# A change to a kernel

A Trainium2 kernel in Tile. Each change is traced through the code before it is run; then its result is given, and at the end why.

## The inputs

From the reference program:

~~~python
D_MODEL = 1024
BATCH = 1
SEQ = 1024
DEPTH = 1
D_CONV = D_MODEL // 2
D_POOL = D_MODEL // 2
D_SC = D_MODEL // 2
CONV_A_K = 31
SC_K = 3
POOL_WINDOWS = (2, 4, 8, 16)
N_POOL_GROUPS = len(POOL_WINDOWS)
POOL_GROUP_DIM = D_POOL // N_POOL_GROUPS
POOL_OUT_DIM = D_MODEL // N_POOL_GROUPS
MAX_WINDOW = max(POOL_WINDOWS)
N_BRANCH = 3
PROJ_SPLITS = (D_CONV, 2 * D_CONV, 2 * D_CONV + D_POOL, 2 * D_CONV + D_POOL + D_SC,
               2 * D_CONV + D_POOL + 2 * D_SC, 2 * D_CONV + D_POOL + 3 * D_SC)
D_IN_PROJ = 2 * D_CONV + D_POOL + 3 * D_SC + N_BRANCH * D_MODEL
N_MEM = 256
XATTN_HEADS = 4
XATTN_HEAD_DIM = D_MODEL // XATTN_HEADS
MOE_GROUPS = 4
EXPERTS_PER_GROUP = 4
N_EXPERTS = MOE_GROUPS * EXPERTS_PER_GROUP
EXPERT_TOP_K = 2
D_EXPERT = D_MODEL // 4
EPS = 1e-6
kernel_name = "hybrid_gated_conv_pool_shortconv_hiermoe"
~~~

The reference program's inputs, by name, type and shape:

~~~text
x: float32 [1, 1024, 1024]
mem: float32 [1, 256, 1024]
norm_mix_g: float32 [1, 1024]
w_in: float32 [1, 1024, 6144]
conv_a_w: float32 [1, 31, 512]
conv_a_b: float32 [1, 512]
ln_a_g: float32 [1, 512]
ln_a_b: float32 [1, 512]
w_a_out: float32 [1, 512, 1024]
w_pool_grp: float32 [1, 4, 128, 256]
pool_scale: float32 [1, 1024]
conv_c_w: float32 [1, 3, 512]
w_c_out: float32 [1, 512, 1024]
w_o: float32 [1, 1024, 1024]
norm_x_g: float32 [1, 1024]
norm_mem_g: float32 [1, 1024]
w_xq: float32 [1, 1024, 1024]
w_xkv: float32 [1, 1024, 2048]
w_xo: float32 [1, 1024, 1024]
norm_ffn_g: float32 [1, 1024]
w_rg: float32 [1, 1024, 4]
b_rg: float32 [1, 4]
w_re: float32 [1, 1024, 16]
b_re: float32 [1, 16]
w_e_gate: float32 [1, 16, 1024, 256]
w_e_up: float32 [1, 16, 1024, 256]
w_e_down: float32 [1, 16, 256, 1024]
norm_f_g: float32 [1024]
~~~

## The kernel

This version passes the check below. Parts that the changes do not touch are left out, as marked.

~~~python
from contextlib import ExitStack
import concourse.bass as bass
import concourse.tile as tile
from concourse import mybir
from concourse.bass import ds
from concourse.masks import make_identity
from concourse._compat import with_exitstack
F32 = mybir.dt.float32
F32R = mybir.dt.float32r
I32 = mybir.dt.int32
AF = mybir.ActivationFunctionType
OP = mybir.AluOpType
AX = mybir.AxisListType
PSUM = bass.MemoryType.PSUM
DRAM = bass.MemoryType.DRAM
P = 128
D = 1024
S = 1024
KD = D // P
NT = S // P
NMEM = 256
NH = 4
NE = 16
# ... lines 24 to 27 left out
BIG = 1e30
YBLK = NE * P
NBLK = S // P
CW = {}
_off = 0
for _n, _w in (("conv_w", 4 * TAPS), ("conv_b", 4), ("ln_g", 4), ("ln_b", 4), ("pool_s", 8),
               ("conv_c", 12), ("gx", 8), ("gf", 8), ("cinv", 64)):
# ... lines 35 to 37 left out
class Split:
    def __init__(self, hi, lo):
        self.hi = hi
        self.lo = lo
    def __getitem__(self, i):
        return Split(self.hi[i], self.lo[i])
def mm3(nc, outs, lhs, rhs, first, last):
    for o, r in zip(outs, rhs):
        nc.tensor.matmul(o, lhsT=lhs.hi, rhs=r.hi, start=first, stop=False)
    for o, r in zip(outs, rhs):
        nc.tensor.matmul(o, lhsT=lhs.hi, rhs=r.lo, start=False, stop=False)
    for o, r in zip(outs, rhs):
        nc.tensor.matmul(o, lhsT=lhs.lo, rhs=r.hi, start=False, stop=last)
class Stream:
    def __init__(self, nc, raw_pool, raw_tag, rings, items, queue):
        self.nc = nc
        self.raw_pool = raw_pool
# ... lines 55 to 60 stand in the diff
        self.got = {}
        self.n_dma = 0
        self.n_split = 0
    def load_to(self, n):
        n = min(n, len(self.items))
        while self.n_dma < n:
            i = self.n_dma
            src = self.items[i][0]
            r = self.raw_pool.tile([P, D], F32, tag=self.raw_tag, bufs=self.raw_bufs, name=f"raw{i}")
            r = r[:, :src.shape[1]]
            self.queue.dma_start(r, src)
            self.raw[i] = r
            self.n_dma += 1
    def split_to(self, n):
        n = min(n, len(self.items))
        self.load_to(n)
# ... lines 77 to 83 stand in the diff
            w = raw.shape[1]
            hi = hi[:, :w]
            lo = lo[:, :w]
            g = self.items[i][1]
            if g is None:
                nc.scalar.copy(hi, raw)
                nc.vector.tensor_tensor(lo, raw, hi.bitcast(F32), op=OP.subtract)
            else:
                nc.scalar.activation(hi, raw, AF.Copy, scale=g)
                nc.vector.scalar_tensor_tensor(lo, raw, g, hi.bitcast(F32), op0=OP.mult, op1=OP.subtract)
            self.got[i] = Split(hi, lo)
            self.n_split += 1
    def get(self, i):
        self.split_to(i + 1)
        return self.got[i]
@with_exitstack
def kernel_body(ctx: ExitStack, tc: tile.TileContext, x, mem, rows, cols, w_in, w_ac,
                             w_pool, w_o, w_qT, w_kv, w_xo, w_r, b_r, w_e, out, dump=None):
    nc = tc.nc
    ctx.enter_context(tc.manual_schedule())
    pe, act, dve, pool_e = nc.tensor, nc.scalar, nc.vector, nc.gpsimd
    dram = ctx.enter_context(tc.tile_pool(name="dram", bufs=1, space=DRAM))
    a_d = dram.tile([KD, P, D], F32, name="a_d")
# ... lines 107 to 112 stand in the diff
    sm = ctx.enter_context(tc.tile_pool(name="sm", bufs=2, space=PSUM))
    small = ctx.enter_context(tc.tile_pool(name="small", bufs=3))
    def acc_tile(name):
        t = acc.tile([P, D], F32, tag="acc", name=name)
        return t
    def halves(ap):
# ... lines 119 to 123 left out
    def col(name, i=0):
        c = CW[name] + i
        return colt[:, c:c + 1]
    def rstd_of(ss, name):
        v = small.tile([P, 1], F32, tag="v", name=f"v_{name}")
        l = small.tile([P, 1], F32, tag="l", name=f"l_{name}")
        y = small.tile([P, 1], F32, tag="y", name=f"y_{name}")
        q = small.tile([P, 1], F32, tag="q", name=f"q_{name}")
        r = small.tile([P, 1], F32, tag="r", name=f"r_{name}")
        dve.tensor_scalar(v, ss, 1.0 / D, EPS, op0=OP.mult, op1=OP.add)
        act.activation(y, v, AF.Sqrt)
        dve.reciprocal(y, y)
        dve.scalar_tensor_tensor(q, y, v, y, op0=OP.mult, op1=OP.mult)
        dve.tensor_scalar(q, q, -0.5, 1.5, op0=OP.mult, op1=OP.add)
        dve.tensor_tensor(r, q, y, op=OP.mult)
        return r
    def sumsq(src, junk, name):
        ss = small.tile([P, 1], F32, tag="ss", name=f"ss_{name}")
        act.activation(junk, src, AF.Square, accum_out=ss)
        return ss
    def transposes(src, name, n=8):
        ps = acc_tile(f"tr_{name}")
        for k in range(n):
            pe.transpose(ps[:, k * P:(k + 1) * P], src[:, k * P:(k + 1) * P], ident)
        return ps
    def split_into(dst, src):
        act.copy(dst.hi, src)
        dve.tensor_tensor(dst.lo, src, dst.hi.bitcast(F32), op=OP.subtract)
    def k8(ap):
        return ap.rearrange("p (k c) -> p k c", k=8)
    mix = ExitStack()
    hpool = mix.enter_context(tc.tile_pool(name="hpool", bufs=1, reuse_waits="tile"))
    hT = Split(hpool.tile([P, KD, S], F32R, name="hTh"), hpool.tile([P, KD, S], F32R, name="hTl"))
    wpool = mix.enter_context(tc.tile_pool(name="wpool", bufs=3, reuse_waits="tile"))
    pre = ExitStack()
    pp = pre.enter_context(tc.tile_pool(name="pp", bufs=1, reuse_waits="tile"))
    memT = Split(pp.tile([P, KD, NMEM], F32R, name="memTh"), pp.tile([P, KD, NMEM], F32R, name="memTl"))
    kT = Split(pp.tile([P, KD, NMEM], F32R, name="kTh"), pp.tile([P, KD, NMEM], F32R, name="kTl"))
    vT = Split(pp.tile([P, KD, NMEM], F32R, name="vTh"), pp.tile([P, KD, NMEM], F32R, name="vTl"))
    g_mem = pp.tile([P, D], F32, name="g_mem")
    g_mix = pp.tile([P, D], F32, name="g_mix")
    xr = {}
    def load_rows(key, src):
        t = pp.tile([P, D], F32, tag="xr", bufs=3, name=f"xr_{key}")
        xr[key] = t
        return t, src
    for i in range(2):
        t, s = load_rows(f"m{i}", mem[i * P:(i + 1) * P, :])
        nc.sync.dma_start(t, s)
    items = [(w_kv[i], None) for i in range(16)] + [(w_qT[i], None) for i in range(8)] \
# ... lines 174 to 184 stand in the diff
        xn = pp.tile([P, D], F32, tag="xn", bufs=2, name=f"xn_{key}")
        xn_of[key] = (xn, sumsq(xr[key], xn, key))
    def prep_scale(key, g):
        xn, ss = xn_of[key]
        dve.scalar_tensor_tensor(xn, xr[key], rstd_of(ss, key), g, op0=OP.mult, op1=OP.mult)
    def prep_tr(key):
        xn, _ = xn_of[key]
        xn_of[key] = transposes(xn, key)
    def prep_ev(key, dst):
        split_into(dst, k8(xn_of.pop(key)))
    def x_load(i):
        t, s = load_rows(i, x[i * P:(i + 1) * P, :])
        pool_e.dma_start(t, s)
# ... lines 198 to 201 left out
    st.split_to(1)
# ... lines 203 to 207 left out
    st.split_to(2)
    st.load_to(4)
    x_load(1)
    xparts = []
    for i in range(NT):
        def part0(i=i):
            if i + 2 < NT:
# ... lines 215 to 220 left out
    def xstep():
        if xparts:
            xparts.pop(0)()
    for c in range(16):
        st.load_to(c + 4)
        st.split_to(c + 3)
# ... lines 227 to 230 left out
        for k in range(KD):
            mm3(nc, [o], w[:, k * P:(k + 1) * P], [memT[:, k, :]], k == 0, k == KD - 1)
        xstep()
        if c % 4 == 3:
            dst = (kT if c < 8 else vT)[:, (c % 8) - 3:(c % 8) + 1, :]
            split_into(dst, ps.rearrange("p (f m) -> p f m", f=4))
    for h in range(NH):
        st.load_to(16 + 2 * h + 5)
        w = [st.get(16 + 2 * h), st.get(16 + 2 * h + 1)]
        st.split_to(16 + 2 * h + 3)
        for g in range(2):
            ps = acc_tile(f"A{h}_{g}")
# ... lines 243 to 246 left out
            ev = pp.tile([P, 4, NMEM], F32, tag="ev", bufs=2, name=f"Aev{h}_{g}")
            xstep()
            act.copy(ev, ps.rearrange("p (i m) -> p i m", i=4))
            nc.sync.dma_start(a_d[4 * g:4 * g + 4, :, h * NMEM:(h + 1) * NMEM].rearrange("i p m -> p i m"), ev)
            if g == 0:
                st.split_to(16 + 2 * h + 4)
    mst_items = []
    W_ITEM = {}
    def add_item(key, ap):
        W_ITEM[key] = len(mst_items)
        mst_items.append((ap, None))
# ... lines 258 to 280 left out
    for j in range(KD):
        h, mt = divmod(j, 2)
        w = [st.get(24 + 2 * h), st.get(24 + 2 * h + 1)]
        if mt == 0:
            st.load_to(24 + 2 * h + 5)
            st.split_to(24 + 2 * h + 3)
        else:
            st.split_to(24 + 2 * h + 4)
        if j == 6:
            mst.load_to(1)
        if j == 7:
            mst.load_to(2)
            mst.split_to(1)
        ps = acc_tile(f"VW{j}")
# ... lines 295 to 297 left out
        ev = pp.tile([P, D], F32, tag="ev", bufs=2, name=f"VWev{j}")
        xstep()
        act.copy(ev, ps)
        nc.sync.dma_start(vw_d[j], ev)
    while xparts:
        xstep()
    pre.close()
    if dump:
        dump("hTh", hT.hi.bitcast(F32))
        dump("hTl", hT.lo.bitcast(F32))
    mg_pool = ctx.enter_context(tc.tile_pool(name="mg", bufs=1, side="right", reuse_waits="tile"))
    merged = mg_pool.tile([P, KD, S], F32, name="merged")
    apool = ExitStack()
    ap_ = apool.enter_context(tc.tile_pool(name="convp", bufs=1, side="right", reuse_waits="tile"))
    mp = mix.enter_context(tc.tile_pool(name="mp", bufs=1, reuse_waits="tile"))
    def tmp_tile(name, w=D):
        t = mp.tile([P, D + PADP], F32, tag="tmp", bufs=4, name=name)
        return t[:, :w]
    fillers = []
    def fill(n):
        for _ in range(n):
            if fillers:
                fillers.pop(0)()
    conv = [ap_.tile([P, S], F32, name=f"conv{i}") for i in range(4)]
    def queue_conv(i, glu):
        def tap0():
            dve.tensor_scalar(conv[i], glu[:, 0:S], col("conv_w", i * TAPS), col("conv_b", i),
                              op0=OP.mult, op1=OP.add)
        fillers.append(tap0)
        for k in range(1, TAPS):
            fillers.append(lambda k=k: dve.scalar_tensor_tensor(
                conv[i], glu[:, k:k + S], col("conv_w", i * TAPS + k), conv[i], op0=OP.mult, op1=OP.add))
    steps = []
    def proj(key, ev, nfill):
        def mm():
            w = mst.get(W_ITEM[key])
            ps = acc_tile(f"ps_{key[1]}")
            for k in range(KD):
                mm3(nc, halves(ps), w[:, k * P:(k + 1) * P],
                    [hT[:, k, 0:512], hT[:, k, 512:1024]], k == 0, k == KD - 1)
            return ps
        steps.append((W_ITEM[key], mm, ev, nfill))
    sig = {}
    def ev_sig(key):
        def f(ps):
            t = tmp_tile(f"sig{key}")
# ... lines 344 to 346 left out
    def stage_a(i):
        proj(("in", T_AG + i), ev_sig(("a", i)), 5)
        def ev(ps):
            glu = ap_.tile([P, PADA + S], F32, tag="glu", bufs=2, name=f"glu{i}")
            pool_e.memset(glu[:, 0:PADA], 0.0)
            dve.tensor_tensor(glu[:, PADA:PADA + S], ps, sig.pop(("a", i)), op=OP.mult)
            queue_conv(i, glu)
        proj(("in", T_AV + i), ev, 5)
    def stage_p(g):
        w = 2 << g
        bh = mp.tile([P, S], F32R, tag="bh", bufs=4, name=f"ph{g}")
        bl = mp.tile([P, S], F32R, tag="bl", bufs=4, name=f"pl{g}")
        pooled = Split(bh, bl)
        def ev_u(ps):
            u = tmp_tile(f"u{g}", D + PADP)
            pool_e.memset(u[:, 0:PADP], 0.0)
# ... lines 363 to 366 left out
            while sh < w:
                nx = tmp_tile(f"s{g}_{sh}", D + PADP)
                dve.tensor_tensor(nx[:, lo + sh:], s[:, lo + sh:], s[:, lo:D + PADP - sh], op=OP.add)
# ... lines 370 to 372 left out
            r = tmp_tile(f"pool{g}")
            dve.scalar_tensor_tensor(r, s[:, PADP:], 1.0 / w, u[:, PADP:], op0=OP.mult, op1=OP.subtract)
            c0 = CW["cinv"] + g * 16
            dve.tensor_tensor(r[:, 0:16], s[:, PADP:PADP + 16], colt[:, c0:c0 + 16], op=OP.mult)
            dve.tensor_tensor(r[:, 0:16], r[:, 0:16], u[:, PADP:PADP + 16], op=OP.subtract)
# ... lines 378 to 381 left out
        for q in range(2):
# ... lines 383 to 388 left out
            def ev(ps, j=j):
                dve.scalar_tensor_tensor(merged[:, j, :], ps, col("pool_s", j), sig.pop(("p", j)),
                                         op0=OP.mult, op1=OP.mult)
            steps.append((W_ITEM[("pool", g)], mm, ev, 0))
    cbr = []
    def stage_c1(i):
        loc = {}
        def ev_x(ps):
            t = tmp_tile(f"cx{i}")
            act.copy(t, ps)
            loc["x"] = t
        def ev_c(ps):
            p = tmp_tile(f"cp{i}", 2 + S)
            pool_e.memset(p[:, 0:2], 0.0)
            dve.tensor_tensor(p[:, 2:2 + S], ps, loc["x"], op=OP.mult)
            c = tmp_tile(f"cc{i}")
# ... lines 405 to 411 left out
            b = Split(mp.tile([P, S], F32R, tag="bh", bufs=4, name=f"cbh{i}"),
                      mp.tile([P, S], F32R, tag="bl", bufs=4, name=f"cbl{i}"))
# ... lines 414 to 418 left out
    def stage_out(br, tg, j, bvec):
# ... lines 420 to 427 left out
        def ev(ps):
# ... lines 429 to 433 left out
    def ln_queue():
# ... lines 435 to 447 left out
        def f_cen(i, h):
            sl = conv[i][:, h * 512:(h + 1) * 512]
            dve.tensor_tensor(sl, sl, loc["mean", h], op=OP.subtract)
        def f_sq(i):
            q = tmp_tile(f"lnsq{i}")
# ... lines 453 to 455 left out
            else:
                dve.tensor_tensor(loc["t"], loc["t"], q, op=OP.add)
        def f_rstd(h):
            var = loc["var", h]
            if h == 0:
                loc["y"] = tmp_tile("lny")
            y = loc["y"][:, h * 512:(h + 1) * 512]
            act.activation(y, var, AF.Sqrt, bias=epst)
            dve.reciprocal(y, y)
        def f_newton(h):
            var = loc["var", h]
            if h == 0:
                loc["q"] = tmp_tile("lnq")
            y = loc["y"][:, h * 512:(h + 1) * 512]
            q = loc["q"][:, h * 512:(h + 1) * 512]
            dve.scalar_tensor_tensor(q, var, EPS, y, op0=OP.add, op1=OP.mult)
            dve.tensor_tensor(q, q, y, op=OP.mult)
            dve.tensor_scalar(q, q, -0.5, 1.5, op0=OP.mult, op1=OP.add)
# ... lines 474 to 476 left out
        def f_silu():
            for i in range(4):
                act.activation(conv[i], conv[i], AF.Silu, scale=col("ln_g", i), bias=col("ln_b", i))
        fillers.append(f_sum)
        fillers.append(lambda: f_add(2))
        fillers.append(lambda: f_add(3))
        for h in range(2):
            fillers.append(lambda h=h: f_red(h, "mean"))
        for i in range(4):
            for h in range(2):
                fillers.append(lambda i=i, h=h: f_cen(i, h))
        for i in range(4):
            fillers.append(lambda i=i: f_sq(i))
        for h in range(2):
            fillers.append(lambda h=h: f_red(h, "var"))
        fillers.append(lambda: (f_rstd(0), f_rstd(1)))
        for h in range(2):
            fillers.append(lambda h=h: f_newton(h))
        for i in range(4):
            fillers.append(lambda i=i: f_z(i))
        fillers.append(f_silu)
# ... lines 498 to 509 left out
    def split_s():
        fill(len(fillers))
        for i in range(4):
            b = Split(mp.tile([P, S], F32R, tag="bh", bufs=4, name=f"sh{i}"),
                      mp.tile([P, S], F32R, tag="bl", bufs=4, name=f"sl{i}"))
            split_into(b, conv[i])
            sbr.append(b)
    a_items = [(w_o[k], None) for k in range(KD)] + [(a_d[k], col("gx", k)) for k in range(KD)] \
        + [(vw_d[k], None) for k in range(KD)] + [(w_e[e, q], None) for e in range(NE) for q in range(6)]
    for n, (wi, mm, ev, nf) in enumerate(steps):
# ... lines 520 to 522 left out
        if n == s_at + 1:
            split_s()
            apool.close()
            w0p = ctx.enter_context(tc.tile_pool(name="w0p", bufs=1, side="right", reuse_waits="tile"))
            ast = Stream(nc, wpool, "raw", [(w0p, "wh3", "wl3", 3)], a_items, nc.sync)
        if n in (s_at + 6, s_at + 9, s_at + 12):
            ast.split_to((n - s_at) // 3 - 1)
        ahead = max(s[0] for s in steps[:n + 3])
        mst.load_to(ahead + 2)
        mst.split_to(ahead + 1)
        ps = mm()
        fill(nf)
        ev(ps)
# ... lines 536 to 590 stand in the diff
    def act_split(name):
        return Split(atp.tile([P, KD, P], F32R, tag="ah", bufs=2, name=f"ah{name}"),
                     atp.tile([P, KD, P], F32R, tag="al", bufs=2, name=f"al{name}"))
    def slot(t):
        return merged[:, :, t * P:(t + 1) * P]
    live = {}
    def post_norm(ps, t, key):
        dve.tensor_tensor(x1[:, t, :], ps, x1[:, t, :], op=OP.add)
        xn = row_tile(f"xn{key}{t}")
        ss = sumsq(x1[:, t, :], xn, f"{key}{t}")
        return xn, rstd_of(ss, f"{key}{t}")
    def post_w(ps, t):
        xn, r = post_norm(ps, t, "w")
        dve.tensor_scalar(xn, x1[:, t, :], r, None, op0=OP.mult)
        live["w", t] = xn
    def tr_back(key, t):
        ps = transposes(live.pop((key, t)), f"{key}{t}")
        act.copy(slot(t), k8(ps))
    def post_s(ps, t):
        sc = 1.0 / 16.0
        mx = sml.tile([P, NH], F32, tag="mx", name=f"mx{t}")
        sums = sml.tile([P, NH], F32, tag="sums", name=f"sums{t}")
        pr = row_tile(f"pr{t}")
        dve.tensor_reduce(mx, ps.rearrange("p (h m) -> p h m", h=NH), axis=AX.X, op=OP.max)
        dve.tensor_scalar(mx, mx, -sc, None, op0=OP.mult)
        for h in range(NH):
            sl = slice(h * NMEM, (h + 1) * NMEM)
            act.activation(pr[:, sl], ps[:, sl], AF.Exp, scale=sc, bias=mx[:, h:h + 1],
                           accum_out=sums[:, h:h + 1])
        dve.reciprocal(sums, sums)
        for h in range(NH):
            sl = slice(h * NMEM, (h + 1) * NMEM)
            dve.tensor_scalar(pr[:, sl], pr[:, sl], sums[:, h:h + 1], None, op0=OP.mult)
        live["s", t] = pr
# ... lines 625 to 630 stand in the diff
        q = sml.tile([P, NE], F32, tag="fm", name=f"fm_{name}")
        qm = sml.tile([P, 1], F32, tag="fmm", name=f"fmm_{name}")
        dve.tensor_reduce(mx, vals, axis=AX.X, op=OP.max)
        dve.scalar_tensor_tensor(q[:, :n], vals, mx, desc[:, :n], op0=OP.is_equal, op1=OP.mult)
        dve.tensor_reduce(qm, q[:, :n], axis=AX.X, op=OP.max)
        dve.tensor_scalar(sel, q[:, :n], qm, None, op0=OP.is_equal)
    def v_tr(t):
        ps = transposes(x1[:, t, :], f"v{t}")
        tT = row_tile(f"tT{t}")
        act.copy(tT, ps)
        live["vt", t] = tT
    def v_logits(t):
        tT = live.pop(("vt", t))
        pr = sm.tile([P, 512], F32, tag="sm", name=f"rt{t}")
        for k in range(KD):
# ... lines 646 to 653 stand in the diff
        mlf = ml.rearrange("p g e -> p (g e)")
# ... lines 655 to 675 stand in the diff
            dve.tensor_scalar(si, s[:, t, :], rowid[:, k, t:t + 1], None, op0=OP.mult)
            ohs.append((oh, si))
        live["oh", t] = ohs
    def v_slots(t):
        ohs = live.pop(("oh", t))
        pi = sm.tile([P, 512], F32, tag="sm", name=f"pi{t}")
        for b in range(2):
            for k, (oh, si) in enumerate(ohs):
                pe.matmul(pi[:, b * NE:(b + 1) * NE], lhsT=oh[:, b * P:(b + 1) * P], rhs=si, start=k == 0, stop=k == 1)
        dve.tensor_tensor(idxf.rearrange("p b e -> p (b e)"), idxf.rearrange("p b e -> p (b e)"),
                          pi[:, 0:2 * NE], op=OP.add)
    posts = [post_w, post_s, post_v]
    mids = {}
    for t in range(NT):
        mids[t + 1, 1] = [lambda t=t: tr_back("w", t)]
        mids[8 + t + 1, 1] = [lambda t=t: tr_back("s", t)]
    for t in range(NT):
        g = 16 + t
        for key, f in (((g + 1, 0), v_tr), ((g + 1, 1), v_logits), ((g + 2, 0), v_rank), ((g + 2, 1), v_slots)):
            mids.setdefault(key, []).append(lambda t=t, f=f: f(t))
    def mid(g, h):
        for f in mids.get((g, h), []):
            f()
    splits = {}
    def act_split_of(g):
# ... lines 701 to 706 stand in the diff
        stage, t = divmod(g, 8)
        a = splits.pop(g)
        ps = acc_tile(f"at{g}")
        w = [ast.get(stage * 8 + k) for k in range(KD)]
        act_split_of(g + 1)
        for k in range(KD):
            mm3(nc, halves(ps), a[:, k, :], halves(w[k]), k == 0, k == KD - 1)
# ... lines 714 to 727 stand in the diff
    v_slots(6)
    v_rank(7)
# ... lines 730 to 765 stand in the diff
    def gather(e, b):
        dst = mslot("x")
# ... lines 768 to 773 stand in the diff
    def x_ev(ps, dst, h):
        split_into(dst[:, 4 * h:4 * h + 4, :], k8(ps)[:, 4 * h:4 * h + 4, :])
    def gate_up(xs, w, name):
        ps = sm.tile([P, 512], F32, tag="sm", name=f"gu{name}")
        for k in range(KD):
            c0 = (k % 2) * 512
# ... lines 780 to 786 stand in the diff
    def act_tr0(sg, name):
        ps = sm.tile([P, 512], F32, tag="sm", name=f"at{name}")
        for f in range(2):
# ... lines 790 to 797 stand in the diff
        for f in range(2):
            mm3(nc, [ps[:, h * 512:(h + 1) * 512]], aT[:, f * P:(f + 1) * P],
                [w[4 + f][:, h * 512:(h + 1) * 512]], f == 0, f == 1)
    def y_out(ps, rows_i):
        ys = mslot("y")
# ... lines 803 to 811 stand in the diff
        dve.tensor_reduce(gv, e4, axis=AX.X, op=OP.add)
        dve.tensor_tensor(m2, m2, m1, op=OP.subtract)
# ... lines 814 to 866 stand in the diff
            pa1 = act_tr0(sg1, f"b{e}")
            down(yps, aT, w, 1)
            aT1 = act_tr1(pa1, f"b{e}")
            yp1 = acc_tile(f"yb{e}")
            down(yp1, aT1, w, 0)
            down(yp1, aT1, w, 1)
            y_out(yp1, rowi[:, 1, e:e + 1])
        with cmp.Else():
# ... lines 875 to 907 stand in the diff
    v = {n: np.asarray(a) for n, a in inputs.items()}
    def col_tiles(w, k):
        return w.reshape(k, P, w.shape[1] // P, P).transpose(2, 1, 0, 3).reshape(-1, P, k * P)
    def chan(w, n):
        return w.reshape(n, P).T
    def taps(w):
# ... lines 914 to 921 left out
    a["rows"] = np.stack([v["norm_mem_g"][0], v["norm_mix_g"][0], v["norm_ffn_g"][0], v["norm_f_g"]])
    a["cols"] = np.concatenate([
        taps(v["conv_a_w"][0]), chan(v["conv_a_b"][0], 4), chan(v["ln_a_g"][0], 4), chan(v["ln_a_b"][0], 4),
        chan(v["pool_scale"][0], 8), taps(v["conv_c_w"][0]), chan(v["norm_x_g"][0], 8), chan(v["norm_ffn_g"][0], 8),
        np.broadcast_to(cinv.reshape(1, 64), (P, 64))], axis=1)
    a["w_in"] = col_tiles(v["w_in"][0], KD)
    a["w_ac"] = np.stack([col_tiles(v[n][0], 4).reshape(4, 2, P, 512).transpose(0, 2, 1, 3).reshape(4, P, D)
                          for n in ("w_a_out", "w_c_out")])
    a["w_pool"] = v["w_pool_grp"][0]
    a["w_o"] = v["w_o"][0].reshape(KD, P, D)
    a["w_qT"] = v["w_xq"][0].T.reshape(KD, P, D)
    a["w_kv"] = col_tiles(v["w_xkv"][0], KD)
    a["w_xo"] = v["w_xo"][0].reshape(KD, P, D)
    a["w_r"] = np.concatenate([v["w_rg"][0], v["w_re"][0]], axis=1).reshape(KD, P, 20).transpose(1, 0, 2)
    a["b_r"] = np.concatenate([v["b_rg"], v["b_re"]], axis=1)
    gu = np.stack([v["w_e_gate"][0], v["w_e_up"][0]], axis=2).reshape(NE, 4, 2, P, 512)
    gu = gu.transpose(0, 1, 3, 2, 4).reshape(NE, 4, P, D)
    a["w_e"] = np.concatenate([gu, v["w_e_down"][0].reshape(NE, 2, P, D)], axis=1)
    return {n: np.ascontiguousarray(a[n]) for n in _ARGS}
def kernel(**inputs):
# ... lines 942 to 946 left out
    for name, a in _layout(inputs).items():
        arrays[f"in_{name}_dram"] = a
        args.append(nc.dram_tensor(f"in_{name}_dram", a.shape, mybir.dt.from_np(a.dtype), kind="ExternalInput").ap())
    args.append(nc.dram_tensor("out_0_dram", (S, D), F32, kind="ExternalOutput").ap())
# ... lines 951 to 953 left out
    return np.asarray(r.results[0]["out_0_dram"]).reshape(1, S, D)
~~~

## The check

Each version is built for the chip and then run in the instruction-level simulator with its race detector on. The run must end, and the outputs must be finite and agree with the reference within bounds. A version can fail by a data race, a semaphore race, a deadlock, NaN or inf, wrong values, a read of memory that it has not written, or a refusal by the build. The simulator fills memory that was never written with NaN and refuses most reads of bytes that still belong to an earlier tile. Tile gives a tile its slot at its first write; tiles of one tag take their slots in the order in which the code first writes them, while other ready work may be reordered; a deadlock over slots is found when the kernel is built.

## Change 1, to the kernel above

~~~diff
--- before.py
+++ after.py
@@ -55,6 +55,7 @@
         self.raw_tag = raw_tag
         self.raw_bufs = 3
         self.rings = rings
+        self.rings_of = lambda i: self.rings[i % len(self.rings)]
         self.items = items
         self.queue = queue
         self.raw = {}
@@ -77,7 +78,7 @@
         nc = self.nc
         while self.n_split < n:
             i = self.n_split
-            pool, th, tl, nb = self.rings[i % len(self.rings)]
+            pool, th, tl, nb = self.rings_of(i)
             hi = pool.tile([P, D], F32R, tag=th, bufs=nb, name=f"wh{i}")
             lo = pool.tile([P, D], F32R, tag=tl, bufs=nb, name=f"wl{i}")
             raw = self.raw.pop(i)
@@ -107,6 +108,8 @@
     vw_d = dram.tile([KD, P, D], F32, name="vw_d")
     t_d = dram.tile([S, D], F32, name="t_d")
     y_d = dram.tile([2 * S + P, D], F32, name="y_d")
+    x2_d = dram.tile([S, D], F32, name="x2_d")
+    tab_d = dram.tile([S, 4], F32, name="tab_d")
     idx_d = dram.tile([NE * (NBLK - 2), P], I32, name="idx_d")
     const = ctx.enter_context(tc.tile_pool(name="const", bufs=1))
     acc = ctx.enter_context(tc.tile_pool(name="acc", bufs=3, space=PSUM))
@@ -174,11 +177,16 @@
         + [(w_xo[i], None) for i in range(8)]
     st = Stream(nc, wpool, "raw", [(wpool, "wh", "wl", 3), (pp, "w2h", "w2l", 2)], items, nc.sync)
     make_identity(nc, ident)
+    zt = pp.tile([P, D], F32, tag="ev", bufs=2, name="zt")
+    pool_e.memset(zt, 0.0)
     pool_e.dma_start(g_mem, rows[0:1, :].to_broadcast([P, D]))
     pool_e.dma_start(g_mix, rows[1:2, :].to_broadcast([P, D]))
     pool_e.dma_start(colt, cols)
     dve.memset(onesm, 1.0 / 512)
     dve.memset(epst, EPS)
+    def clear_y(n0, n1):
+        for n in range(n0, n1):
+            pool_e.dma_start(y_d[n * P:(n + 1) * P, :], zt)
     st.load_to(2)
     xn_of = {}
     def prep_square(key):
@@ -536,55 +544,64 @@
     if dump:
         dump("merged", merged)
     mix.close()
-    xpool = ctx.enter_context(tc.tile_pool(name="xpool", bufs=1, reuse_waits="tile"))
+    rp = ctx.enter_context(tc.tile_pool(name="rp", bufs=1, reuse_waits="tile"))
+    att = ExitStack()
+    xpool = att.enter_context(tc.tile_pool(name="xpool", bufs=1, reuse_waits="tile"))
     x1 = xpool.tile([P, NT, D], F32, name="x1")
-    grow = xpool.tile([P, D], F32, tag="grow", name="grow")
+    sml = att.enter_context(tc.tile_pool(name="sml", bufs=2, reuse_waits="tile"))
+    atp = att.enter_context(tc.tile_pool(name="atp", bufs=1, reuse_waits="tile"))
+    ringp = ctx.enter_context(tc.tile_pool(name="ringp", bufs=1, side="right", reuse_waits="tile"))
+    NB = 7
+    ring_a = (w0p, "wh3", "wl3", 3)
+    ring_b = (ringp, "wh7", "wl7", NB)
+    ast.rings = [ring_a] * 3 + [ring_b] * NB
+    ast.raw_pool = ringp
+    ast.raw_tag = "raw2"
+    ast.raw_bufs = 4
+    grow = xpool.tile([P, D], F32, name="grow")
     w_rt = xpool.tile([P, KD, 20], F32, name="w_rt")
     b_rt = xpool.tile([P, 20], F32, name="b_rt")
-    rp = ctx.enter_context(tc.tile_pool(name="rp", bufs=1, reuse_waits="tile"))
-    ringp = ctx.enter_context(tc.tile_pool(name="ringp", bufs=1, side="right", reuse_waits="tile"))
-    sml = ctx.enter_context(tc.tile_pool(name="sml", bufs=2, reuse_waits="tile"))
-    atp = ctx.enter_context(tc.tile_pool(name="atp", bufs=1, reuse_waits="tile"))
-    ast.rings = [ast.rings[0]] * 3 + [(ringp, "wh7", "wl7", 6)] * 6
-    ast.raw_pool = ringp
-    ast.raw_tag = "raw2"
-    ast.raw_bufs = 3
-    for t in range(NT):
-        pool_e.dma_start(x1[:, t, :], x[t * P:(t + 1) * P, :])
-    pool_e.dma_start(grow, rows[2:3, :].to_broadcast([P, D]))
-    pool_e.dma_start(w_rt, w_r)
-    pool_e.dma_start(b_rt, b_r.to_broadcast([P, 20]))
-    for k in range(KD):
-        dve.tensor_scalar(w_rt[:, k, :], w_rt[:, k, :], col("gf", k), None, op0=OP.mult)
-    iota256 = rp.tile([P, 256], F32, name="iota256")
-    pool_e.iota(iota256, pattern=[[1, 256]], base=0, channel_multiplier=0, allow_small_or_imprecise_dtypes=True)
-    desc = rp.tile([P, NE], F32, name="desc")
-    pool_e.iota(desc, pattern=[[-1, NE]], base=NE, channel_multiplier=0, allow_small_or_imprecise_dtypes=True)
+    iota256 = xpool.tile([P, 256], F32, name="iota256")
+    desc = xpool.tile([P, NE], F32, name="desc")
+    tri = xpool.tile([P, P], F32, name="tri")
     rowid = rp.tile([P, 2, NT], F32, name="rowid")
-    pool_e.iota(rowid, pattern=[[S, 2], [P, NT]], base=1, channel_multiplier=1, allow_small_or_imprecise_dtypes=True)
     dumpid = rp.tile([P, 1], F32, name="dumpid")
-    pool_e.iota(dumpid, pattern=[[0, 1]], base=2 * S + 1, channel_multiplier=1, allow_small_or_imprecise_dtypes=True)
-    tri = rp.tile([P, P], F32, name="tri")
-    pool_e.iota(tri, pattern=[[1, P]], base=0, channel_multiplier=-1, allow_small_or_imprecise_dtypes=True)
-    dve.tensor_scalar(tri, tri, 0.0, None, op0=OP.is_gt)
     ones = rp.tile([P, P], F32, name="ones")
-    dve.memset(ones, 1.0)
     lg = rp.tile([P, NT, 20], F32, name="lg")
     s1 = rp.tile([P, NT, NE], F32, name="s1")
     s2 = rp.tile([P, NT, NE], F32, name="s2")
-    rank = rp.tile([P, NT, NE], F32, name="rank")
+    gs = rp.tile([P, NT, 4], F32, name="gs")
+    rank = rp.tile([P, NT, 20], F32, name="rank")
     gm = rp.tile([P, NT], F32, name="gm")
     m1 = rp.tile([P, NT], F32, name="m1")
     m2 = rp.tile([P, NT], F32, name="m2")
     r12 = rp.tile([P, 2, NT], F32, name="r12")
-    msum = rp.tile([P, NE], F32, name="msum")
-    dve.memset(msum, 0.0)
+    msum = rp.tile([P, 20], F32, name="msum")
     idxf = rp.tile([P, 2, NE], F32, name="idxf")
-    dve.memset(idxf, 0.0)
     rowi = rp.tile([P, 2, NE], I32, name="rowi")
     toki = rp.tile([P, 2, NE], I32, name="toki")
-    cnt = rp.tile([P, NE], F32, name="cnt")
-    cnti = rp.tile([P, NE + 1], I32, name="cnti")
+    cnti = rp.tile([P, 20], I32, name="cnti")
+    cntf = rp.tile([P, 20], F32, name="cntf")
+    def x_again(t):
+        if t < NT:
+            pool_e.dma_start(x1[:, t, :], x[t * P:(t + 1) * P, :])
+    def routing_loads():
+        pool_e.dma_start(grow, rows[2:3, :].to_broadcast([P, D]))
+        pool_e.dma_start(w_rt, w_r)
+        pool_e.dma_start(b_rt, b_r.to_broadcast([P, 20]))
+        small_int = dict(allow_small_or_imprecise_dtypes=True)
+        pool_e.iota(iota256, pattern=[[1, 256]], base=0, channel_multiplier=0, **small_int)
+        pool_e.iota(desc, pattern=[[-1, NE]], base=NE, channel_multiplier=0, **small_int)
+        pool_e.iota(rowid, pattern=[[S, 2], [P, NT]], base=1, channel_multiplier=1, **small_int)
+        pool_e.iota(dumpid, pattern=[[0, 1]], base=2 * S + 1, channel_multiplier=1, **small_int)
+        pool_e.iota(tri, pattern=[[1, P]], base=0, channel_multiplier=-1, **small_int)
+    def routing_consts():
+        for k in range(KD):
+            dve.tensor_scalar(w_rt[:, k, :], w_rt[:, k, :], col("gf", k), None, op0=OP.mult)
+        dve.tensor_scalar(tri, tri, 0.0, None, op0=OP.is_gt)
+        dve.memset(ones, 1.0)
+        dve.memset(msum, 0.0)
+        dve.memset(idxf, 0.0)
     def row_tile(name):
         t = atp.tile([P, D], F32, tag="xn", bufs=3, name=name)
         return t
@@ -625,6 +642,7 @@
     def post_v(ps, t):
         xn, r = post_norm(ps, t, "v")
         dve.scalar_tensor_tensor(xn, x1[:, t, :], r, grow, op0=OP.mult, op1=OP.mult)
+        pool_e.dma_start(x2_d[t * P:(t + 1) * P, :], x1[:, t, :])
         pool_e.dma_start(t_d[t * P:(t + 1) * P, :], xn)
         live["v", t] = r
     def first_max(vals, n, sel, mx, name):
@@ -646,8 +664,8 @@
             pe.matmul(pr[:, 0:20], lhsT=tT[:, k * P:(k + 1) * P], rhs=w_rt[:, k, :], start=k == 0, stop=k == KD - 1)
         dve.scalar_tensor_tensor(lg[:, t, :], pr[:, 0:20], live.pop(("v", t)), b_rt, op0=OP.mult, op1=OP.add)
         gsel = sml.tile([P, 4], F32, tag="gsel", name=f"gsel{t}")
-        first_max(lg[:, t, 0:4], 4, gsel, gm[:, t:t + 1], f"g{t}")
-        dve.tensor_scalar(gsel, gsel, -1.0, BIG, op0=OP.add, op1=OP.mult)
+        first_max(lg[:, t, 0:4], 4, gs[:, t, :], gm[:, t:t + 1], f"g{t}")
+        dve.tensor_scalar(gsel, gs[:, t, :], -1.0, BIG, op0=OP.add, op1=OP.mult)
         ml = sml.tile([P, 4, 4], F32, tag="ml", name=f"ml{t}")
         dve.tensor_tensor(ml, lg[:, t, 4:20].rearrange("p (g e) -> p g e", g=4),
                           gsel[:, :, None].to_broadcast([P, 4, 4]), op=OP.add)
@@ -655,21 +673,22 @@
         first_max(mlf, NE, s1[:, t, :], m1[:, t:t + 1], f"a{t}")
         dve.scalar_tensor_tensor(mlf, s1[:, t, :], -2.0 * BIG, mlf, op0=OP.mult, op1=OP.add)
         first_max(mlf, NE, s2[:, t, :], m2[:, t:t + 1], f"b{t}")
-        both = sml.tile([P, NE], F32, tag="both", name=f"both{t}")
-        dve.tensor_tensor(both, s1[:, t, :], s2[:, t, :], op=OP.add)
+        both = sml.tile([P, 20], F32, tag="both", name=f"both{t}")
+        dve.tensor_tensor(both[:, 0:NE], s1[:, t, :], s2[:, t, :], op=OP.add)
+        dve.tensor_copy(both[:, NE:20], gs[:, t, :])
         live["both", t] = both
     def v_rank(t):
         both = live.pop(("both", t))
         prk = sm.tile([P, 512], F32, tag="sm", name=f"rk{t}")
-        pe.matmul(prk[:, 0:NE], lhsT=ones, rhs=msum, start=True, stop=False)
-        pe.matmul(prk[:, 0:NE], lhsT=tri, rhs=both, start=False, stop=True)
-        dve.tensor_copy(rank[:, t, :], prk[:, 0:NE])
+        pe.matmul(prk[:, 0:20], lhsT=ones, rhs=msum, start=True, stop=False)
+        pe.matmul(prk[:, 0:20], lhsT=tri, rhs=both, start=False, stop=True)
+        dve.tensor_copy(rank[:, t, :], prk[:, 0:20])
         dve.tensor_tensor(msum, msum, both, op=OP.add)
         junk = sml.tile([P, NE], F32, tag="junk", name=f"junk{t}")
         ohs = []
         for k, s in ((0, s1), (1, s2)):
             r = r12[:, k, t:t + 1]
-            dve.scalar_tensor_tensor(junk, s[:, t, :], 1.0, rank[:, t, :], op0=OP.mult, op1=OP.mult, accum_out=r)
+            dve.scalar_tensor_tensor(junk, s[:, t, :], 1.0, rank[:, t, 0:NE], op0=OP.mult, op1=OP.mult, accum_out=r)
             oh = atp.tile([P, 256], F32, tag="oh", bufs=2, name=f"oh{k}_{t}")
             dve.tensor_scalar(oh, iota256, r, None, op0=OP.is_equal)
             si = sml.tile([P, NE], F32, tag=f"si{k}", name=f"si{k}_{t}")
@@ -701,6 +720,9 @@
         if g < 24:
             splits[g] = act_split(f"g{g}")
             split_into(splits[g], slot(g % 8))
+    x_again(0)
+    x_again(1)
+    EW = 24
     act_split_of(0)
     ast.split_to(8)
     for g in range(24):
@@ -714,14 +736,17 @@
             if k == 3:
                 mid(g, 0)
         mid(g, 1)
+        x_again(g + 2)
+        if g == 8:
+            routing_loads()
+        if g == 10:
+            routing_consts()
         if t == 0:
-            ast.split_to(stage * 8 + 9)
-            ast.load_to(stage * 8 + 12)
+            ast.split_to(stage * 8 + 10)
+            ast.load_to(stage * 8 + 14)
         if t == 7:
             ast.split_to(stage * 8 + 16)
         posts[stage](ps, t)
-        if dump and g == 7:
-            dump("x1", x1)
     v_tr(7)
     v_rank(6)
     v_logits(7)
@@ -730,36 +755,33 @@
     v_slots(7)
     if dump:
         dump("x2", x1)
+    att.close()
+    ET = mybir.EngineType
+    CALC = [ET.PE, ET.Activation, ET.DVE]
+    CALC_P = CALC + [ET.Pool]
+    mo = ctx.enter_context(tc.tile_pool(name="mo", bufs=1, reuse_waits="tile"))
+    ring_c = (mo, "wh2", "wl2", 12 - 3 - NB)
+    ast.rings_of = lambda i: ([ring_a] * 3 + [ring_b] * NB + [ring_c] * 2)[(i - EW) % 12]
+    raw_m = {"n": 0}
     def slot_rows(src, rows_i, toks_i, n, name):
-        e = sml.tile([P, n], F32, tag="se", bufs=1, name=f"se{name}")
-        g = sml.tile([P, n], F32, tag="sg2", bufs=1, name=f"sg{name}")
+        e = mo.tile([P, n], F32, tag="se", name=f"se{name}")
+        g = mo.tile([P, n], F32, tag="sg2", name=f"sg{name}")
         dve.tensor_scalar(e, src, 0.0, dumpid, op0=OP.is_equal, op1=OP.mult)
         dve.scalar_tensor_tensor(e, src, -1.0, e, op0=OP.add, op1=OP.add)
-        dve.tensor_copy(rows_i, e)
         dve.tensor_scalar(g, e, float(S), -float(S), op0=OP.is_ge, op1=OP.mult)
         dve.tensor_tensor(g, g, e, op=OP.add)
+        dve.tensor_copy(rows_i, e)
         dve.tensor_scalar(e, g, float(S), None, op0=OP.is_lt)
-        dve.tensor_tensor(g, g, e, op=OP.mult)
-        dve.tensor_copy(toks_i, g)
+        dve.tensor_tensor(toks_i, g, e, op=OP.mult)
     def flat(ap):
         return ap.rearrange("p b e -> p (b e)")
     slot_rows(flat(idxf), flat(rowi), flat(toki), 2 * NE, "m")
     pc = sm.tile([P, 512], F32, tag="sm", name="pc")
-    pe.matmul(pc[:, 0:NE], lhsT=ones, rhs=msum, start=True, stop=True)
-    dve.tensor_copy(cnti[:, 0:NE], pc[:, 0:NE])
-    cmax = sml.tile([P, 1], F32, tag="cmax", name="cmax")
-    dve.tensor_reduce(cmax, pc[:, 0:NE], axis=AX.X, op=OP.max)
-    dve.tensor_copy(cnti[:, NE:NE + 1], cmax)
-    pool_e.dma_start(grow, rows[3:4, :].to_broadcast([P, D]))
-    if dump:
-        dump("rowi", rowi)
-        dump("cnti", cnti)
-        dump("rank", rank)
-        dump("s1", s1)
-        dump("s2", s2)
-    mslots = {"x": 0, "y": 0}
+    pe.matmul(pc[:, 0:20], lhsT=ones, rhs=msum, start=True, stop=True)
+    mslots = {"x": 0, "y": 0, "f": 0}
     def mslot(kind):
-        i = mslots[kind] % 4 + (0 if kind == "x" else 4)
+        n, base = {"x": (3, 0), "y": (2, 3), "f": (3, 5)}[kind]
+        i = mslots[kind] % n + base
         mslots[kind] += 1
         return merged[:, i, :]
     xg = {}
@@ -768,6 +790,14 @@
         pool_e.indirect_dma_start(out=dst, out_offset=None, in_=t_d[:, :],
                                   in_offset=bass.IndirectOffsetOnAxis(ap=toki[:, b, e:e + 1], axis=0))
         xg[e, b] = dst
+    def count_of(e, engines):
+        return nc.values_load(cnti[0:1, e:e + 1], engines=engines, min_val=0, max_val=S)
+    gather(0, 0)
+    dve.tensor_copy(cntf, pc[:, 0:20])
+    dve.tensor_copy(cnti, cntf)
+    def xs_tile(name):
+        return Split(mo.tile([P, KD, P], F32R, tag="xh", bufs=3, name=f"xh{name}"),
+                     mo.tile([P, KD, P], F32R, tag="xl", bufs=3, name=f"xl{name}"))
     def x_tr(src, ps, ks):
         for k in ks:
             pe.transpose(ps[:, k * P:(k + 1) * P], src[:, k * P:(k + 1) * P], ident)
@@ -780,7 +810,7 @@
             mm3(nc, [ps], xs[:, k, :], [w[k // 2][:, c0:c0 + 512]], k == 0, k == KD - 1)
         return ps
     def act_of(ps, name):
-        sg = atp.tile([P, 256], F32, tag="sg", bufs=2, name=f"sg{name}")
+        sg = mo.tile([P, 256], F32, tag="sg", bufs=2, name=f"sg{name}")
         act.activation(sg, ps[:, 0:256], AF.Silu)
         dve.tensor_tensor(sg, sg, ps[:, 256:512], op=OP.mult)
         return sg
@@ -790,8 +820,8 @@
             pe.transpose(ps[:, f * P:(f + 1) * P], sg[:, f * P:(f + 1) * P], ident)
         return ps
     def act_tr1(ps, name):
-        aT = Split(atp.tile([P, 2 * P], F32R, tag="aTh", bufs=2, name=f"aTh{name}"),
-                   atp.tile([P, 2 * P], F32R, tag="aTl", bufs=2, name=f"aTl{name}"))
+        aT = Split(mo.tile([P, 2 * P], F32R, tag="aTh", bufs=2, name=f"aTh{name}"),
+                   mo.tile([P, 2 * P], F32R, tag="aTl", bufs=2, name=f"aTl{name}"))
         split_into(aT, ps[:, 0:2 * P])
         return aT
     def down(ps, aT, w, h):
@@ -803,9 +833,31 @@
         act.copy(ys, ps)
         pool_e.indirect_dma_start(out=y_d[:, :], out_offset=bass.IndirectOffsetOnAxis(ap=rows_i, axis=0),
                                   in_=ys, in_offset=None)
-    EW = 24
-    def late_weights():
-        e4 = sml.tile([P, NT, 4], F32, tag="e4", bufs=1, name="e4")
+    grow2 = mo.tile([P, D], F32, name="grow2")
+    tab = mo.tile([P, NT, 4], F32, name="tab")
+    stab = mo.tile([P, NT, 4], F32, name="stab")
+    posf = mo.tile([P, NT], F32, name="posf")
+    posi = mo.tile([P, NT], I32, name="posi")
+    cum = mo.tile([P, 5], F32, name="cum")
+    flagf = mo.tile([P, 4, NT], F32, name="flagf")
+    flagi = mo.tile([P, 4, NT], I32, name="flagi")
+    e4 = mo.tile([P, NT, 4], F32, name="e4")
+    gv = mo.tile([P, NT], F32, name="gv")
+    def order_a():
+        pool_e.dma_start(grow2, rows[3:4, :].to_broadcast([P, D]))
+        dve.memset(cum[:, 0:1], 0.0)
+        for g in range(4):
+            dve.tensor_tensor(cum[:, g + 1:g + 2], cum[:, g:g + 1], cntf[:, NE + g:NE + g + 1], op=OP.add)
+        dve.tensor_tensor(e4, rank[:, :, NE:20], cum[:, None, 0:4].to_broadcast([P, NT, 4]), op=OP.add)
+        dve.tensor_tensor(e4, e4, gs, op=OP.mult)
+        dve.tensor_reduce(posf, e4, axis=AX.X, op=OP.add)
+        dve.tensor_copy(posi, posf)
+        for g in range(4):
+            dve.tensor_scalar(flagf[:, g, :], rowid[:, 0, :], cum[:, g + 1:g + 2], None, op0=OP.is_le)
+    def order_b():
+        for g in range(3, 0, -1):
+            dve.tensor_tensor(flagf[:, g, :], flagf[:, g, :], flagf[:, g - 1, :], op=OP.subtract)
+        dve.tensor_copy(flagi, flagf)
         for t in range(NT):
             dve.tensor_scalar(e4[:, t, :], lg[:, t, 0:4], gm[:, t:t + 1], None, op0=OP.subtract)
         act.activation(e4, e4, AF.Exp)
@@ -814,53 +866,88 @@
         act.activation(m2, m2, AF.Exp)
         dve.tensor_scalar(m1, m2, 1.0, None, op0=OP.add)
         dve.tensor_tensor(gv, gv, m1, op=OP.mult)
-        dve.reciprocal(wts[:, 0, :], gv)
-        dve.tensor_tensor(wts[:, 1, :], wts[:, 0, :], m2, op=OP.mult)
-    gv = rp.tile([P, NT], F32, name="gv")
-    wts = rp.tile([P, 2, NT], F32, name="wts")
-    ET = mybir.EngineType
-    gate_eng = [ET.PE, ET.Activation, ET.DVE]
-    def count_of(e, engines):
-        return nc.values_load(cnti[0:1, e:e + 1], engines=engines, min_val=0, max_val=S)
-    gather(0, 0)
+        dve.reciprocal(gv, gv)
+        dve.tensor_copy(tab[:, :, 2], gv)
+        dve.tensor_tensor(tab[:, :, 3], gv, m2, op=OP.mult)
+        dve.tensor_scalar(tab[:, :, 0:2].bitcast(I32), rowid.rearrange("p k t -> p t k"), -1.0, None, op0=OP.add)
+        for t in range(NT):
+            pool_e.indirect_dma_start(out=tab_d[:, :],
+                                      out_offset=bass.IndirectOffsetOnAxis(ap=posi[:, t:t + 1], axis=0),
+                                      in_=tab[:, t, :], in_offset=None)
+        pool_e.dma_start(stab, tab_d.rearrange("(q p) c -> p q c", p=P))
+    fin = {}
+    def flag_of(g, q, engines):
+        return nc.values_load(flagi[0:1, g, q:q + 1], engines=engines, min_val=0, max_val=1)
+    def fin_gather(g, q):
+        n = fin.setdefault("n", 0)
+        fin["n"] += 1
+        if n % 2:
+            bufs = [mo.tile([P, D], F32, tag=f"fb{i}", name=f"fb{i}_{g}_{q}") for i in range(3)]
+        else:
+            bufs = [mslot("f") for i in range(3)]
+        with tc.If(flag_of(g, q, [ET.Pool]) > 0):
+            for dst, src, c in ((bufs[0], x2_d, 0), (bufs[1], y_d, 0), (bufs[2], y_d, 1)):
+                pool_e.indirect_dma_start(
+                    out=dst, out_offset=None, in_=src[:, :],
+                    in_offset=bass.IndirectOffsetOnAxis(ap=stab[:, q, c:c + 1].bitcast(I32), axis=0))
+        fin[g, q] = bufs
+    def fin_combine(g, q):
+        xq, y1, y2 = fin.pop((g, q))
+        with tc.If(flag_of(g, q, [ET.Activation, ET.DVE, ET.Pool]) > 0):
+            dve.scalar_tensor_tensor(xq, y1, stab[:, q, 2:3], xq, op0=OP.mult, op1=OP.add)
+            dve.scalar_tensor_tensor(xq, y2, stab[:, q, 3:4], xq, op0=OP.mult, op1=OP.add)
+            ss = sumsq(xq, y1, f"f{g}_{q}")
+            dve.scalar_tensor_tensor(y2, xq, rstd_of(ss, f"f{g}_{q}"), grow2, op0=OP.mult, op1=OP.mult)
+            pool_e.indirect_dma_start(out=out[:, :], out_offset=bass.IndirectOffsetOnAxis(
+                ap=stab[:, q, 0:1].bitcast(I32), axis=0), in_=y2, in_offset=None)
+    def fin_tasks(g):
+        todo = [lambda: fin_gather(g, 0)]
+        for q in range(NT):
+            if q + 1 < NT:
+                todo.append(lambda q=q: fin_gather(g, q + 1))
+            todo.append(lambda q=q: fin_combine(g, q))
+        return todo
     with tc.If(count_of(0, [ET.Pool]) > P):
         gather(0, 1)
-    xs0 = act_split("e0")
+    xs0 = xs_tile("0")
     ps = acc_tile("xe0")
     for h in range(2):
         x_tr(xg[0, 0], ps, range(4 * h, 4 * h + 4))
         x_ev(ps, xs0, h)
+    side = [order_a, order_b]
     for e in range(NE):
         w = [ast.get(EW + 6 * e + q) for q in range(6)]
         if e + 1 < NE:
             gather(e + 1, 0)
-        xs1 = Split(atp.tile([P, KD, P], F32R, tag="bh", bufs=1, name=f"bh{e}"),
-                    atp.tile([P, KD, P], F32R, tag="bl", bufs=1, name=f"bl{e}"))
-        with tc.If(count_of(e, gate_eng) > P):
+        xs1 = xs_tile(f"b{e}")
+        with tc.If(count_of(e, CALC) > P):
             xp1 = acc_tile(f"xb{e}")
             for h in range(2):
                 x_tr(xg[e, 1], xp1, range(4 * h, 4 * h + 4))
                 x_ev(xp1, xs1, h)
         gu = gate_up(xs0, w, f"{e}")
+        ast.split_to(EW + 6 * e + 9)
         sg = act_of(gu, f"{e}")
         if e + 1 < NE:
             with tc.If(count_of(e + 1, [ET.Pool]) > P):
                 gather(e + 1, 1)
             xps = acc_tile(f"xe{e + 1}")
-            xs0 = act_split(f"e{e + 1}")
+            xs0 = xs_tile(f"{e + 1}")
             x_tr(xg[e + 1, 0], xps, range(4))
             x_ev(xps, xs0, 0)
-        ps = act_tr0(sg, f"{e}")
+        pa = act_tr0(sg, f"{e}")
         if e + 1 < NE:
             x_tr(xg[e + 1, 0], xps, range(4, 8))
-        aT = act_tr1(ps, f"{e}")
+        aT = act_tr1(pa, f"{e}")
         if e + 1 < NE:
             x_ev(xps, xs0, 1)
-        if e == 0:
-            late_weights()
-        ast.split_to(EW + 6 * e + 9)
+        ast.split_to(EW + 6 * e + 12)
+        ast.load_to(EW + 6 * e + 18)
+        for _ in range(4 if e > 1 else 1):
+            if side:
+                side.pop(0)()
         yps = acc_tile(f"y{e}")
-        with tc.If(count_of(e, gate_eng + [ET.Pool]) > P) as cmp:
+        with tc.If(count_of(e, CALC_P) > P) as cmp:
             gu1 = gate_up(xs1, w, f"b{e}")
             sg1 = act_of(gu1, f"b{e}")
             down(yps, aT, w, 0)
@@ -875,33 +962,10 @@
             down(yps, aT, w, 0)
             down(yps, aT, w, 1)
         y_out(yps, rowi[:, 0, e:e + 1])
-        ast.split_to(EW + 6 * e + 12)
-        ast.load_to(EW + 6 * e + 15)
-    ys = {}
-    def y_load(t):
-        for k in range(2):
-            yt = mslot("xy"[k])
-            nc.sync.dma_start(yt, y_d[k * S + t * P:k * S + (t + 1) * P, :])
-            ys[t, k] = yt
-    outs = {}
-    def fin_a(t):
-        for k in range(2):
-            dve.scalar_tensor_tensor(x1[:, t, :], ys[t, k], wts[:, k, t:t + 1], x1[:, t, :], op0=OP.mult, op1=OP.add)
-        if t + 4 < NT:
-            y_load(t + 4)
-        xn = row_tile(f"o{t}")
-        outs[t] = (xn, sumsq(x1[:, t, :], xn, f"o{t}"))
-    def fin_b(t):
-        xn, ss = outs[t]
-        dve.scalar_tensor_tensor(xn, x1[:, t, :], rstd_of(ss, f"o{t}"), grow, op0=OP.mult, op1=OP.mult)
-        act.dma_start(out[t * P:(t + 1) * P, :], xn)
-    for t in range(4):
-        y_load(t)
-    for t in range(NT):
-        fin_a(t)
-        if t:
-            fin_b(t - 1)
-    fin_b(NT - 1)
+        if e % 4 == 3:
+            side += fin_tasks(e // 4)
+    while side:
+        side.pop(0)()
 _ARGS = ["x", "mem", "rows", "cols", "w_in", "w_ac", "w_pool", "w_o", "w_qT", "w_kv", "w_xo", "w_r", "b_r", "w_e"]
 def _layout(inputs):
     import numpy as np
~~~

### Trace

1. The hunks, in order.
 - Stream: `rings_of` becomes the ring chooser, by default `self.rings[i % len(self.rings)]`.
 - DRAM: `x2_d` and `tab_d` are added.
 - `zt` (pool pp, tag "ev") is memset, and `clear_y` is defined.
 - Pools: `rp` now lies below `att` (xpool, sml, atp). ringp has 7 slots and raw2 has 4. Constants are set up in functions called at g == 8 and g == 10.
 - Routing: `gs` and 20-wide `rank`, `both` and `msum`; `post_v` stores x1 in `x2_d`.
 - Attention loop: `split_to(stage*8+10)`, `load_to(stage*8+14)`, and x rows loaded by `x_again`.
 - `att.close()`, then pool `mo`, `ring_c` and a new `rings_of`.
 - `order_a`, `order_b`, `fin_gather` and `fin_combine` replace the tail. In the expert loop, `split_to(EW + 6*e + 12)` moves ahead of the If.

2. Is y_d cleared? `clear_y` is defined and no printed line calls it; left-out lines are untouched by the diff, so they cannot name it. y_d therefore gets data only from `y_out`. `zt` is written once and never read, which is harmless.

3. Does the attention phase fit in SBUF? Bytes per partition:
 - Right side: merged 32768 + w0p 24576 + ringp 57344 + raw2 16384 = 131072.
 - xpool: 32768 + 4096 + 640 + 80 + 1024 + 64 + 512 = 39184.
 - atp: xn 12288 + ah 8192 + al 8192 + oh 2048 = 30720.
 - rp: about 3800. sml: about 904.
 - const and small, as far as printed: about 2050.

 The total is about 207.7 KB against about 212,800 bytes (the Trainium skill's SBUF page gives about 208 KiB as usable). Padding small tiles to 32 bytes adds under 1 KB. It fits by the printed tiles. After `att.close()`, mo needs about 65 KB where about 70 KB was released, so that fits too.

4. Are the routing constants written before use? `routing_loads()` runs at g = 8 and `routing_consts()` at g = 10. The first `post_v` is g = 16 and the first `v_logits` is mid(17, 1). `x_again(0)` and `x_again(1)` precede the loop, and g = 0..5 load rows 2..7 before `posts[0]` reads them. Both close.

5. Which slots do the attention weights take? `ast.rings = [ring_a] * 3 + [ring_b] * NB` has length 10, and until `att.close()` the chooser is i % 10. Items 0..2 sit in ring_a, as they did under the one-ring list. Items 3..9 take the seven b slots.
 - g = 0: `split_to(10)` makes 10 live items in 10 slots.
 - g = 7: `split_to(16)` comes after that step's matmuls, so items 0..7 are finished. Items 10..12 go to a and 13..15 to b.
 - g = 16: `split_to(26)` puts 24 and 25 in b (24 % 10 = 4), replacing 14 and 15 from the finished stage 1.
 - g = 23: `split_to(32)` adds 26..29 to b and 30, 31 to a.

 No item is displaced while it still has readers, so this phase closes.

6. What do the rings hold on entry to the expert loop? Ring b has 23, 24, 25, 26, 27, 28, 29: seven slots, with 23 finished. Ring a has 30, 31 and the finished 22. Ring c is empty with `12 - 3 - NB` = 2 slots.

7. The new chooser is `([ring_a] * 3 + [ring_b] * NB + [ring_c] * 2)[(i - EW) % 12]`. It would fit 12 live items if items 24..26 were in a and 27..33 in b. Items 24..31 were placed by i % 10 instead.
 - Item 32: index 8, ring b, takes the slot of 23.
 - Item 33: index 9, ring b. Its slots hold 24..29 and 32, so it needs item 24 released.
 - Items 34 and 35: ring c, both free.

8. When is item 33 written, and when is 24 last read? In e = 0, `w` is items 24..29. After `gate_up(xs0, w, ...)`, `split_to(33)` writes item 32. Then `ast.split_to(EW + 6 * e + 12)` is split_to(36) and writes 33, 34 and 35. Only afterwards comes `with tc.If(count_of(e, CALC_P) > P) as cmp:` with `gu1 = gate_up(xs1, w, f"b{e}")`. `gate_up` reads `w[k // 2]` for k = 0..7, which is items 24..27, and `down` reads 28 and 29. So each of 24..29 has a reader after the line that writes 33, and no b slot is free there.

9. Can the branch drop that wait? The If is decided at run time, but its readers exist at build time and a tile's release depends on all its accessors. The old code had `ast.split_to(EW + 6 * e + 12)` after the If and only +9 before it: nine items for 3 + 6 slots. The removed placement was what kept item 33's counterpart behind the last readers.

10. Could other work be taken first, so that the If runs before the copy for 33? The body needs xs1, aT, `w` and sm and acc slots, none of which come from item 33. A free reordering could therefore escape. Against it, the kernel enters `tc.manual_schedule()`. In written order ACT has `nc.scalar.copy(hi, raw)` for 33 ahead of the branch's `act_of`, and the slot is asked for before its releasing readers are emitted. How far manual scheduling may move a whole If is not printed.

11. Does it recur at e = 1? `split_to(39)` writes 36, 37, 38 to ring a, holding 22, 30, 31. Item 36 takes 22's slot, and 37 needs item 30, which is `w[0]` of e = 1 and is read again in that expert's If. The mismatch hits a second time.

12. The new ending is a separate question: is block q complete when its flag is set? `rowid` at partition 0 is 1 + 128q. The flag is `rowid[:, 0, :] <= cum[:, g+1]`, and `flag_of` reads `flagi[0:1, g, q:q+1]`, so partition 0. With cum[1] = 260 for instance, block 2 (positions 256..383) gives 257 <= 260 and is flagged for g = 0, although only 4 of its tokens belong to group 0. The differencing in `order_b` leaves no second visit. The tasks popped in e = 4 are gather 0, gather 1, combine 0 and gather 2, all before e = 4's `y_out`.

13. What would that read? Rows of y_d for group 1 tokens, which experts 4..7 have not yet written; step 2 showed nothing clears them. In the simulator they hold NaN. A straddled boundary is avoided only if every group count sum is a multiple of 128. This is a run-time fault, later than any build-time one.

14. Remaining operands. `tab[:, :, 0:2].bitcast(I32)` is a same-size view written by VectorE. `gs`, `cntf` and `rank` are written before `order_a`. The eight scatters fill every tab_d row because `posi` is a permutation. PSUM still uses three 2-bank acc tiles and two 1-bank sm tiles, 8 banks. These close.

15. Weighing. Two faults stand. The slot cycle on ring b in e = 0 (33 waits for 24, whose later readers stand behind it) is met first, when the kernel is built, provided the written order is kept. If the scheduler lifts the If ahead, the early finalisation of straddling blocks would bring NaN from y_d. The forecast is a deadlock over weight slots.

Verdict before the run: it deadlocks (chance of passing: 5 in 100).

### Result

The version deadlocked.

~~~text
DeadlockException: Deadlock detected!
Tile raw37_7753 (needed by I-7754, InstDMACopy from kernel.py::72) is waiting for a slot of tag 'raw2' of pool 'ringp' (bufs=4); all of that tag's slots are held by raw33_7733, raw34_7735, raw35_7737, raw36_7751.
Tile wh33_7739 (needed by I-7741, InstTensorCopy from kernel.py::90) is waiting for a slot of tag 'wh7' of pool 'ringp' (bufs=7); all of that tag's slots are held by wh24_6464, wh25_6468, wh26_7438, wh27_7442, wh28_7446, wh29_7450, wh32_7690.
If the tiles on a line above must be live at the same time, raise bufs= for their tag or give some of them another tag.
  line 1015, in kernel: with tile.TileContext(nc) as tc:
~~~

## Trying a fix

Steps 7 and 8 hold: wh33 waits on tag 'wh7', whose seven slots hold wh24 to wh29 and wh32. The chooser must continue the placement of step 6. Step 12's flag and the loads to +18, past raw2's four slots ahead of the If, are mended too.

~~~diff
--- before.py
+++ after.py
@@ -762,5 +762,5 @@
     mo = ctx.enter_context(tc.tile_pool(name="mo", bufs=1, reuse_waits="tile"))
     ring_c = (mo, "wh2", "wl2", 12 - 3 - NB)
-    ast.rings_of = lambda i: ([ring_a] * 3 + [ring_b] * NB + [ring_c] * 2)[(i - EW) % 12]
+    ast.rings_of = lambda i: ([ring_b] * 6 + [ring_a] * 2 + [ring_b] * (NB - 6) + [ring_a] + [ring_c] * 2)[(i - EW) % 12]
     raw_m = {"n": 0}
     def slot_rows(src, rows_i, toks_i, n, name):
@@ -854,5 +854,6 @@
         dve.tensor_copy(posi, posf)
         for g in range(4):
-            dve.tensor_scalar(flagf[:, g, :], rowid[:, 0, :], cum[:, g + 1:g + 2], None, op0=OP.is_le)
+            dve.tensor_scalar(flagf[:, g, :], rowid[:, 0, :], float(P - 1), cum[:, g + 1:g + 2],
+                              op0=OP.add, op1=OP.is_le)
     def order_b():
         for g in range(3, 0, -1):
@@ -943,5 +944,5 @@
             x_ev(xps, xs0, 1)
         ast.split_to(EW + 6 * e + 12)
-        ast.load_to(EW + 6 * e + 18)
+        ast.load_to(EW + 6 * e + 16)
         for _ in range(4 if e > 1 else 1):
             if side:
~~~

Item 32 takes 23's slot, 33 takes 22's in ring a, 34 and 35 take ring c; items 36 to 41 follow 24 to 29, and the period of 12 repeats. At most four raws are unsplit. A block is flagged when 128(q + 1) <= cum[g + 1], so each is flagged once and complete. Slot counts and totals stay. The remaining risk is the untried new ending: its conditional gathers, register loads and scatters. Chance of passing: 73 in 100.

The patched version passed the check.

The pass confirms the new slot order; no hunk was tested alone, so neither the reach of +16 nor the flag's bound is proven by itself, and the patched version was not run on a chip. The line on raw37 in the message follows from the line on wh33: raw37 needs the slot of raw33, which is read only by the split that waits for wh33. No run shows that the loads to +18 were a fault of their own. The sentence on at most four unsplit raws holds in the expert loop only: at g = 7 `split_to(16)` writes the loads of raws 14 and 15 while raws 10 to 13 are unsplit, and the patched version passes with that. The patch cures the fault for the check. It asks for two items less of load-ahead in the expert loop and leaves the early `split_to` in place.

## Why change 1 failed

The rule: when every slot of its tag is held, a tile gets one only once an earlier tile is released, and a tile's release waits for all its accessors, those in an untaken branch included. That is how Tile works; the chip has no part in it. Before the change, `ast.split_to(EW + 6 * e + 12)` stood after the If, with only +9 ahead of it, and nine slots sufficed. With +12 ahead of the If twelve slots suffice too, but only if the chooser gives each new item a ring with a slot that is empty or whose item is finished.

On a chip. The build stops while the instructions are being ordered, so no program exists and nothing reaches a chip.

The trace in hindsight. The forecast was right, and steps 7 and 8 decided it.

Step 10's doubt, whether the whole If could be lifted ahead, is settled: it was not. Step 3's constants, "as far as printed", rest partly on left-out lines. Step 11's second wait was never reached, and the patched version removes it.

The straddling blocks of steps 12 and 13 were not reached in the failing version, since the build stopped first. The patched version bounds the flag by a block's last position, so no run shows what the old flag would have done.

To carry over. When a ring chooser is swapped in mid-stream, list which items each ring already holds under the old rule, then place the next items by the new rule. Check that the readers which release each needed slot do not themselves wait, through data or through their place in an engine's order, for the write that needs it. Readers that all stand before that line are the simple safe case; a load on another queue may stand ahead of them in the code.
